# A change to a kernel

A Trainium2 kernel in raw Bass. Each change is traced through the code before it is run; then its result is given, and at the end why.

## The inputs

From the reference program:

~~~python
D_MODEL = 1024
BATCH = 1
SEQ = 512
DEPTH = 1
DEC_BATCH = 1
DEC_SEQ = 32
PAST_LEN = 256
CHUNK = 64
GMLP_CHUNK = 128
GMLP_GROUPS = 8
WIDTH_A = D_MODEL
GMLP_HEAD = WIDTH_A // GMLP_GROUPS
WIDTH_B = D_MODEL
CONV_WIDTH = 3
D_FF = ((8 * D_MODEL // 3 + 255) // 256) * 256
EPS = 1e-6
SPLITS = (WIDTH_A, WIDTH_A, WIDTH_B, WIDTH_B, WIDTH_B, D_MODEL, D_MODEL)
IN_COLS = sum(SPLITS)
SPLIT_IDX = tuple(int(i) for i in np.cumsum(SPLITS)[:-1])
kernel_name = "hybrid_gmlp_shortconv_streaming_step"
_drawn_inputs = setup_inputs
def setup_inputs(seed: int = 0) -> dict:
    key = jax.random.key(seed)
    ks = jax.random.split(key, 20)
    f32 = jnp.float32
    def nrm(k, shape, scale):
        return jax.random.normal(k, shape, f32) * scale
    return {
        "x_prompt": nrm(ks[0], (BATCH, SEQ, D_MODEL), 1.0),
        "x_sample": nrm(ks[1], (DEC_BATCH, DEC_SEQ, D_MODEL), 1.0),
        "state_conv": nrm(ks[2], (DEPTH, DEC_BATCH, CONV_WIDTH - 1, WIDTH_B), 1.0),
        "norm_mix": 1.0 + nrm(ks[3], (DEPTH, D_MODEL), 0.02),
        "w_in": nrm(ks[4], (DEPTH, D_MODEL, IN_COLS), D_MODEL ** -0.5),
        "gmlp_ln_g": 1.0 + nrm(ks[5], (DEPTH, WIDTH_A), 0.02),
        "gmlp_ln_b": nrm(ks[6], (DEPTH, WIDTH_A), 0.02),
        "w_s": nrm(ks[7], (DEPTH, GMLP_GROUPS, GMLP_CHUNK, GMLP_CHUNK), GMLP_CHUNK ** -0.5),
        "b_s": 1.0 + nrm(ks[8], (DEPTH, GMLP_GROUPS, GMLP_CHUNK), 0.02),
        "conv_w": nrm(ks[9], (DEPTH, CONV_WIDTH, WIDTH_B), CONV_WIDTH ** -0.5),
        "w_pa": nrm(ks[10], (DEPTH, WIDTH_A, D_MODEL), WIDTH_A ** -0.5),
        "w_pb": nrm(ks[11], (DEPTH, WIDTH_B, D_MODEL), WIDTH_B ** -0.5),
        "w_o": nrm(ks[12], (DEPTH, D_MODEL, D_MODEL), 0.5 * D_MODEL ** -0.5),
        "norm_ffn": 1.0 + nrm(ks[13], (DEPTH, D_MODEL), 0.02),
        "w_gate": nrm(ks[14], (DEPTH, D_MODEL, D_FF), D_MODEL ** -0.5),
        "w_up": nrm(ks[15], (DEPTH, D_MODEL, D_FF), D_MODEL ** -0.5),
        "w_down": nrm(ks[16], (DEPTH, D_FF, D_MODEL), 0.5 * D_FF ** -0.5),
        "norm_final": 1.0 + nrm(ks[17], (D_MODEL,), 0.02),
    }
def setup_inputs(seed=0):
    import zlib
    import numpy as np
    out = dict(_drawn_inputs(seed))
    spreads = {}
    factors = {'gmlp_ln_g': 20.011,
     'gmlp_ln_b': 20.207,
     'b_s': 21.651,
     'norm_ffn': 6.997,
     'norm_final': 23.437,
     'state_conv': 3.262}
    for name, (base, spread) in spreads.items():
        noise = np.random.default_rng([zlib.crc32(name.encode()), seed]).standard_normal(out[name].shape)
        drawn = base * np.exp(spread * noise) if base else spread * noise
        out[name] = __import__('jax').numpy.asarray(drawn.astype(out[name].dtype))
    for name, factor in factors.items():
        out[name] = (out[name] * factor).astype(out[name].dtype)
    return out
~~~

## The kernel

This version passes the check below. Parts that the changes do not touch are left out, as marked.

~~~python
from contextlib import ExitStack
import concourse.bass as bass
from concourse import mybir
F32 = mybir.dt.float32
F32R = mybir.dt.float32r
ALU = mybir.AluOpType
ACT = mybir.ActivationFunctionType
P = 128
EPS = 1e-6
PHASES = {
    "v": (1, 4, 2),
    "mix": (4, 4, 2),
# ... lines 13 to 23 left out
XFORMS = 7
# ... lines 25 to 37 left out
class Phase:
# ... lines 39 to 45 left out
    def unit(self, j, s):
        return self.unit0 + s + self.units * j
    def loads(self, j, s):
        return (self.load0 + s) // 2 + 1 + self.units // 2 * j
    def tile(self, j, s, i=0):
        return self.tile0 + s * self.per_unit + i + self.units * self.per_unit * j
# ... lines 52 to 55 left out
    def out_before(self, j, s, i=0):
        p = self.pair(s, i)
        return self.taken[p] + self.in_iter(p, s) + self.in_iter(p, self.units) * j
def make_phases():
    unit, load, tile, taken, made = 0, 0, 0, [0, 0], {}
    for name in PHASES:
        ph = made[name] = Phase(name, unit, load, tile, tuple(taken))
        unit += ph.iters * ph.units if ph.per_unit else 0
        load += ph.iters * ph.units
        tile += ph.iters * ph.units * ph.per_unit
        for p in range(2):
            taken[p] += ph.in_iter(p, ph.units) * ph.iters
    return made
def trunk_kernel(nc, x_prompt, x_sample, state_conv, norm_mix, w_in, ln_g, ln_b, w_s, b_s, conv_w,
                 w_pa, w_pb, w_o, norm_ffn, w_gate, w_up, w_down, norm_final,
                 y_prompt, y_sample, conv_prompt, conv_sample, v_sample):
    D = w_in.shape[1]
    NP, NS = x_prompt.shape[1], x_sample.shape[1]
    N = NP + NS
    HALF = N // 2
    KD = D // P
    NF = 2 * w_gate.shape[0]
    NF1 = 2 * PHASES["ffn_1"][0]
    NF2 = NF - NF1
    CH = NP // P
    ROWS = [P] * CH + [NS]
    UNIT = KD * 2 * P
# ... lines 83 to 88 stand in the diff
    H0 = XFORMS * KQ * HALF // N
    ACT_BLOCKS = max(3 * KD, H0 + NF1)
    Q1 = 2 * PHASES["ffn_1"][0]
    Q2 = 2 * PHASES["ffn_2"][0]
    ph = make_phases()
    ctx = ExitStack()
    with ctx:
        start = (nc.sbuf_base + 63) // 64 * 64
        place = [start]
        def sb(name, shape, dt=F32, at=None):
            size = 4
            for n in shape[1:]:
                size *= n
            off = place[0] if at is None else at
            t = nc.alloc_sbuf_tensor_at(name, shape, dt, offset=off)
            if at is None:
                place[0] = off + (size + 31) // 32 * 32
            return t, off
        w_raw, _ = sb("w_raw", [P, 2, UNIT])
        w_hi, w_hi_at = sb("w_hi", [P, 2, UNIT], F32R)
        w_lo, w_lo_at = sb("w_lo", [P, 2, UNIT], F32R)
        act_hi, hi_at = sb("act_hi", [P, ACT_BLOCKS, N], F32R)
        act_lo, lo_at = sb("act_lo", [P, ACT_BLOCKS, N], F32R)
        XN, B0, A0, M0 = 0, KD, 2 * KD, 2 * KD
        resid, resid_at = sb("resid", [P, KD, N])
        tok, tok_at = sb("tok", [P, CH + 1, D])
        wsbs, wsbs_at = sb("wsbs", [P, 2, D])
        v_stage, _ = sb("v_stage", [P, CH + 1, P])
        ident, _ = sb("ident", [P, P])
        ones, _ = sb("ones", [P, P])
# ... lines 119 to 134 left out
        msq, _ = sb("msq", [P, CH + 1])
        root, _ = sb("root", [P, CH + 1])
        rstd, _ = sb("rstd", [P, CH + 1])
        newton, _ = sb("newton", [P, CH + 1])
        assert place[0] <= nc.sbuf_usable_end
        g1_rows, _ = sb("g1_rows", [KD, P], at=hi_at + A0 * N * 4)
        lng_rows, _ = sb("lng_rows", [NS, D], at=hi_at + A0 * N * 4 + 4 * D)
        lnb_rows, _ = sb("lnb_rows", [NS, D], at=hi_at + A0 * N * 4 + 8 * D)
        ws_in, _ = sb("ws_in", [P, KD, P], at=hi_at + A0 * N * 4 + 12 * D)
        r_diag_x, _ = sb("r_diag_x", [P, CH + 1, P], at=lo_at + A0 * N * 4)
        junk, _ = sb("junk", [P, D], at=lo_at + A0 * N * 4 + 8 * D)
        gelu_v, _ = sb("gelu_v", [P, 2, N], at=lo_at + A0 * N * 4 + 12 * D)
        v_out, _ = sb("v_out", [NS, D], at=lo_at + A0 * N * 4 + 12 * D)
        xf_hi, _ = sb("xf_hi", [P, XFORMS, KQ, HALF], F32R, at=hi_at)
        xf_lo, _ = sb("xf_lo", [P, XFORMS, KQ, HALF], F32R, at=lo_at)
        assert XFORMS * KQ * HALF * 4 <= H0 * N * 4
        f_hi = w_hi[:].rearrange("p s n -> p (s n)")[:, 0:NPROD * QUAD].rearrange("p (f n) -> p f n", f=NPROD)
        f_lo = w_lo[:].rearrange("p s n -> p (s n)")[:, 0:NPROD * QUAD].rearrange("p (f n) -> p f n", f=NPROD)
        y_tok, _ = sb("y_tok", [P, CH + 1, D], at=hi_at)
        gf_all, _ = sb("gf_all", [P, D], at=lo_at)
        y_sq, _ = sb("y_sq", [P, 2, N], at=lo_at + 4 * D)
        y_sum, _ = sb("y_sum", [P, N], at=lo_at + 4 * D + 8 * N)
        x_last, _ = sb("x_last", [P, 2, N], at=lo_at + 4 * D + 12 * N)
# ... lines 158 to 165 left out
        r_all, _ = sb("r_all", [P, N], at=tok_at + 4 * N)
        gate_sb, _ = sb("gate_sb", [P, 2, N], at=tok_at + 8 * N)
        up_sb, _ = sb("up_sb", [P, 2, N], at=tok_at + 16 * N)
# ... lines 169 to 182 left out
        ps_main = ctx.enter_context(nc.psum_tensor("ps_main", [P, 2, 2, 512], F32))
        ps_t = ctx.enter_context(nc.psum_tensor("ps_t", [P, 2, 512], F32))
        ps_g = ctx.enter_context(nc.psum_tensor("ps_g", [P, 2, 512], F32))
# ... lines 186 to 191 left out
        def sem(name):
            return ctx.enter_context(nc.semaphore(name))
# ... lines 194 to 205 left out
        lo_ready = sem("lo_ready")
        first_hi = sem("first_hi")
        first_lo = sem("first_lo")
        tile_half = sem("tile_half")
        dve_out = [sem(f"dve_out{p}") for p in range(2)]
# ... lines 211 to 222 left out
        msq_done = sem("msq_done")
        root_done = sem("root_done")
# ... lines 225 to 272 left out
        rstd_ready = sem("rstd_ready")
        y_turned = sem("y_turned")
        y_in_tok = sem("y_in_tok")
        ysq_done = sem("ysq_done")
        ysum_done = sem("ysum_done")
        ysums_turned = sem("ysums_turned")
        y_ready = sem("y_ready")
# ... lines 280 to 290 left out
        def _(sp):
            def row_blocks(w, rows, n, width):
                return w[0, rows, bass.ds(width * n, width)].rearrange("(k p) n -> p k n", p=P)
            def slot_free(p, j, s):
                sp.wait_ge(raw_loaded[s % 2], 16)
                sp.wait_ge(lo_ready, p.unit(j, s) - 2)
            def load(p, j, s, w, n):
                slot_free(p, j, s)
                dst = w_raw[:, s % 2, :].rearrange("p (k n) -> p k n", k=KD)
                sp.dma_start(dst, row_blocks(w, slice(0, D), n, 2 * P)).then_inc(raw_loaded[s % 2], 16)
            def load_quads(p, j, s, q, w, n):
                sp.wait_ge(raw_loaded[s % 2], 16)
                if q is None:
                    sp.wait_ge(lo_ready, p.unit0 + s - 2)
                else:
                    sp.wait_ge(form_lo, NPROD * (q - 2) + NPROD - 1)
                src = w[bass.ds(n, 1)].rearrange("a p m -> (a p) m")
                sp.dma_start(w_raw[:, s % 2, :], src).then_inc(raw_loaded[s % 2], 16)
# ... lines 309 to 314 left out
            def load_down(p, j, s, row, blocks, q=None):
# ... lines 316 to 320 left out
                dst = w_raw[:, s % 2, 0:blocks * P].rearrange("p (k n) -> p k n", k=blocks)
                src = row_blocks(w_down, slice(row, row + blocks * P), 2 * j + s, P)
                sp.dma_start(dst, src).then_inc(raw_loaded[s % 2], 16)
            def x_rows(c):
                return x_prompt[0, c * P:(c + 1) * P, :] if c < CH else x_sample[0]
            def load_x(c):
                sp.dma_start(tok[0:ROWS[c], c, :], x_rows(c)).then_inc(x_loaded[c], 16)
# ... lines 328 to 332 left out
            for n, done in ((0, raw_loaded[0]), (1, first_loaded)):
                dst = w_raw[:, 0, n * UNIT // 2:(n + 1) * UNIT // 2].rearrange("p (k n) -> p k n", k=KD // 2)
                sp.dma_start(dst, row_blocks(w_in, slice(n * D // 2, (n + 1) * D // 2), V0, 2 * P)).then_inc(done, 16)
# ... lines 336 to 338 left out
            dst = w_raw[:, 1, :].rearrange("p (k n) -> p k n", k=KD)
            sp.dma_start(dst, row_blocks(w_in, slice(0, D), V0 + 1, 2 * P)).then_inc(raw_loaded[1], 16)
            r = 0
            for src, n in ((state_conv[0, 0].rearrange("w (m c) -> (w m) c", c=P), 2 * KD),
# ... lines 343 to 346 left out
                sp.dma_start(rows64[r:r + n, :], src).then_inc(rows_loaded, 16)
                r += n
            sp.dma_start(ws_in[:], w_s[0].rearrange("g i j -> i g j")).then_inc(ws_loaded, 16)
            sp.dma_start(bs_all[:].rearrange("p g i -> p (g i)"),
                         b_s.rearrange("a g i -> a (g i)").to_broadcast((P, D))).then_inc(bs_loaded, 16)
            sp.dma_start(lng_rows[:], ln_g[0:1, :].to_broadcast((NS, D))).then_inc(ln_loaded, 16)
            sp.dma_start(lnb_rows[:], ln_b[0:1, :].to_broadcast((NS, D))).then_inc(ln_loaded, 16)
            sp.wait_ge(first_lo, 2)
            sp.dma_start(w_raw[:, 0, :].rearrange("p (k n) -> p k n", k=KD),
                         row_blocks(w_in, slice(0, D), V0 + 2, 2 * P)).then_inc(raw_loaded[0], 16)
# ... lines 357 to 393 left out
            sp.dma_start(gf_all[:], norm_final.rearrange("(a d) -> a d", a=1).to_broadcast((P, D))).then_inc(gf_loaded, 16)
# ... lines 395 to 398 left out
            for c in range(CH + 1):
                if c in ACT_Y:
                    sp.wait_ge(y_ready_act, ACT_Y.index(c) + 1)
                else:
                    sp.wait_ge(y_ready, c + 1 - sum(a < c for a in ACT_Y))
                dst = y_prompt[0, c * P:(c + 1) * P, :] if c < CH else y_sample[0]
                sp.dma_start(dst, y_tok[0:ROWS[c], c, :]).then_inc(stored, 16)
# ... lines 406 to 408 left out
        def _(pe):
            def product_half(p, j, s, i, h, blocks, x0, width, ready=None):
# ... lines 411 to 413 left out
                for k in range(blocks):
# ... lines 415 to 417 left out
                    whi = w_hi[:, s % 2, at:at + P]
                    wlo = w_lo[:, s % 2, at:at + P]
                    xhi, xlo = act_hi[:, x0 + k, tok_h], act_lo[:, x0 + k, tok_h]
# ... lines 421 to 423 left out
                last.then_inc(tile_half, 1)
            def pair_free(p, j, s, i):
                pair = p.pair(s, i)
                if p.name != "v" or s:
                    pe.wait_ge(dve_out[pair], p.out_before(j, s, i))
            def unit(p, j, s, x0, blocks=KD, ready=None, behind={}):
                pe.wait_ge(lo_ready, p.unit(j, s))
                for i in range(p.per_unit):
                    pair_free(p, j, s, i)
                    for h in p.halves(i):
                        product_half(p, j, s, i, h, blocks, x0, 2 * P if p.per_unit == 2 else P,
                                     ready if i == 0 and s == 0 else None)
                        if (i, h) in behind:
                            behind[i, h]()
# ... lines 438 to 441 left out
            def turn_tokens(out, src):
                for c in range(CH + 1):
                    dst = out[0:P, 0, c * P:(c + 1) * P] if c < CH else out[0:NS, 1, 0:P]
                    last = pe.transpose(dst, src[:, c * P:c * P + ROWS[c]], ident[:, :])
                return last
            def spread(diag, ready, chunks, done):
                pe.wait_ge(ready, chunks)
                for c in range(CH + 1):
                    n = ROWS[c]
                    dst = ps_g[:, 0, c * P:(c + 1) * P] if c < CH else ps_g[:, 1, 0:NS]
# ... lines 452 to 455 left out
            pe.transpose(ps_main[:, 1, 0, 0:KD], g1_rows[:, :], ident[0:KD, 0:KD]).then_inc(g1_turned, 1)
            for c in range(CH + 1):
# ... lines 458 to 460 left out
                turn_blocks(x_blocks[c], tok[:, c, :], ROWS[c]).then_inc(x_turned, 1)
# ... lines 462 to 481 left out
            for t in range(1, 2 * pv.units):
                s, i = divmod(t, 2)
                if i == 0:
                    pe.wait_ge(lo_ready, s)
# ... lines 486 to 490 left out
                if t == 1:
                    pe.wait_ge(rows_loaded, 80)
                    pe.wait_ge(rx_ready, 1)
                    pe.transpose(ps_g[:, 0, 0:8 * KD], rows64[:, :], ident[0:8 * KD, 0:8 * KD]).then_inc(rows_turned, 1)
# ... lines 495 to 527 left out
            pe.transpose(ps_t[0:4 * KD, 0, 0:P], states[:].rearrange("p w m -> p (w m)"), ident[:, :]).then_inc(states_turned, 1)
# ... lines 529 to 539 left out
            for j in range(2):
                for s in range(2):
                    unit(p, j, s, M0, ready=lambda k, h: pe.wait_ge(m_ready, 2 * k + h + 1))
# ... lines 543 to 549 left out
            def seven(q, s, first=False, behind={}, bank_c=None):
                for f, (_, _, x, bank) in enumerate(PRODUCTS):
# ... lines 552 to 559 left out
                    if f == 5 and bank_c is not None:
                        pe.wait_ge(dve_out[1], bank_c)
# ... lines 562 to 566 left out
                    for k in range(KQ):
                        if first:
                            pe.wait_ge(xf_ready, NPROD * k + X_ORDER.index(x) + 1)
                        whi, wlo = f_hi[:, f, k * P:(k + 1) * P], f_lo[:, f, k * P:(k + 1) * P]
                        xhi, xlo = xf_hi[:, x, k, :], xf_lo[:, x, k, :]
                        pe.matmul(out, whi, xhi, start=opens and k == 0, stop=False, skip_group_check=not opens)
                        pe.matmul(out, whi, xlo, start=False, stop=False, skip_group_check=not opens)
                        last = pe.matmul(out, wlo, xhi, start=False, stop=k == KQ - 1, skip_group_check=not opens)
                    last.then_inc(form_used, 1)
                    if f in behind:
                        behind[f]()
            pe.wait_ge(states_ready, 1)
            pe.wait_ge(dve_out[0], ph["ffn_1"].taken[0])
            seven(0, 0, first=True, behind={4: norm_sums}, bank_c=ph["ffn_1"].taken[1] - 1)
            pe.wait_ge(dve_out[1], ph["ffn_1"].taken[1])
            seven(1, 1, behind={1: lambda: spread(r_diag, diag_ready, CH + 1, r_turned)})
# ... lines 583 to 592 left out
            unit(p, 0, 0, H0, NF1, ready=down_ready(0))
            pe.wait_ge(quad_out, 4 * (Q1 - 1) + 4)
            unit(p, 0, 1, H0, NF1)
            with pe.Fori(1, 4) as j:
                for s in range(2):
                    unit(p, j, s, H0, NF1)
            pe.wait_ge(dve_out[0], ph["ffn_2"].taken[0])
            seven(Q1, 0, bank_c=ph["ffn_2"].taken[1])
            seven(Q1 + 1, 1)
            with pe.Fori(1, NF2 // 2) as j:
                seven(Q1 + 2 * j, 0)
                seven(Q1 + 2 * j + 1, 1)
            p = ph["down_2"]
            def down(j, s, ready=None):
                unit(p, j, s, H0, NF2, ready=ready)
            def turn_y(j, s):
                pe.wait_ge(dve_out[s], p.out_before(j, s) + 2)
                turn_tokens(ps_misc[s], x_last[:, s, :]).then_inc(y_turned, 1)
            pe.wait_ge(quad_out, 4 * (Q1 + Q2 - 2) + 4)
            down(0, 0, ready=down_ready(NF1))
            pe.wait_ge(quad_out, 4 * (Q1 + Q2 - 1) + 4)
            with pe.Fori(0, 3) as j:
                down(j, 1)
# ... lines 616 to 632 stand in the diff
                slot = (s + 1) % 2
                act.wait_ge(raw_loaded[slot], 16 * p.loads(j, s + 1))
                wait(act, tile_half, 2 * p.tile(j, s))
                if norm:
                    hi_times_norm(slot, range(KD)).then_inc(hi_ready, 1)
                else:
                    act.copy(w_hi[:, slot, :], w_raw[:, slot, :]).then_inc(hi_ready, 1)
            def hi_times_norm(slot, blocks):
                for k in blocks:
                    at = slice(k * 2 * P, (k + 1) * 2 * P)
                    last = act.activation(w_hi[:, slot, at], w_raw[:, slot, at], ACT.Copy,
                                          scale=g1_cols[:, k:k + 1])
                return last
            act.wait_ge(stats_set, 4)
            act.activation(junk[:, 0:1], sumsq[:, 0:1], ACT.Sqrt).then_inc(squares_done, 1)
            act.wait_ge(g1_turned, 1)
            act.copy(g1_cols[:], ps_main[:, 1, 0, 0:KD]).then_inc(g1_ready, 1)
            act.wait_ge(g1_ready, 1)
            def take_x(c):
                act.wait_ge(x_turned, c + 1)
                act.copy(act_hi[:, XN:XN + KD, c * P:c * P + ROWS[c]],
                         x_blocks[c][:, :, 0:ROWS[c]]).then_inc(x_hi, 1)
            def first_unit(n, loaded):
                act.wait_ge(loaded, 16)
                hi_times_norm(0, range(n * KD // 2, (n + 1) * KD // 2)).then_inc(first_hi, 1)
            def squares(c):
                n = ROWS[c]
                act.wait_ge(x_loaded[c], 16)
                act.wait_ge(squares_done, c + 1)
                act.activation(junk[0:n, :], tok[0:n, c, :], ACT.Square,
# ... lines 663 to 673 left out
            act.wait_ge(msq_done, 1)
            act.activation(root[:], msq[:], ACT.Sqrt).then_inc(root_done, 1)
            p = ph["v"]
            for t in range(2 * p.units):
                s, i = divmod(t, 2)
                if i == 0:
                    split_hi(p, 0, s, norm=True)
                act.wait_ge(dve_out[i], p.out_before(0, s, i) + 2)
                act.activation(gelu_v[:, i, :], gelu_v[:, i, :], ACT.Gelu).then_inc(gelu_done, 1)
                if t == 1:
                    act.wait_ge(rows_turned, 1)
                    act.copy(cols64[:], ps_g[:, 0, 0:8 * KD]).then_inc(cols_ready, 1)
# ... lines 686 to 689 left out
            def mix(j):
                split_hi(p, j, 0, norm=True)
                if isinstance(j, int):
                    act.wait_ge(msq_done, 2)
                    act.activation(root[:], msq[:], ACT.Sqrt).then_inc(root_done, 1)
# ... lines 695 to 697 left out
                for i in range(2):
                    act.wait_ge(dve_out[i], p.out_before(j, 3, i) + 2)
# ... lines 700 to 703 left out
            def sigmoids(p, j):
                split_hi(p, j, 0)
                for i in range(2):
                    act.wait_ge(dve_out[i], p.out_before(j, 0, i) + 2)
# ... lines 708 to 734 left out
            def turned_hi(n, out, src, x):
                act.activation(out, src, ACT.Copy, scale=cols64[:, 5 * KD + x:5 * KD + x + 1]).then_inc(xf_split, 1)
            def take_out(n):
                j, s = divmod(n, 2)
                lo, hi = n, n + KQ
                act.wait_ge(dve_out[0], p.out_before(j, s, 0) + 2)
# ... lines 741 to 745 left out
                act.activation(squared[:, 0, :], resid[:, lo, :], ACT.Square).then_inc(sq_done, 1)
                act.wait_ge(dve_out[1], p.out_before(j, s, 1) + 1)
# ... lines 748 to 755 left out
                act.wait_ge(dve_out[1], p.out_before(j, s, 1) + 2)
# ... lines 757 to 759 left out
                act.activation(squared[:, 1, :], resid[:, hi, :], ACT.Square).then_inc(sq_done, 1)
                act.wait_ge(xsum_made, 4 * n + 4)
                act.copy(xf_hi[:, S4, n, :], xsum[:, 3, :]).then_inc(xf_split, 1)
            def first_forms(p, q, j, s):
                act.wait_ge(raw_loaded[0], 16 * ph["ffn_1" if q == 0 else "ffn_2"].loads(0, 0))
                act.wait_ge(tile_half, 2 * p.tile(j, s))
                for f in range(4):
                    form(q, 0, f)
            def rest_of_forms(p, q):
                act.wait_ge(tile_half, 2 * p.tile(p.iters, 0))
# ... lines 770 to 783 left out
            def h_high(j, i, n):
                act.wait_ge(h_made, n)
                act.copy(act_hi[:, H0 + 2 * j + i, :], up_sb[:, i, :]).then_inc(h_hi, 1)
            def seven(p, q, j, s, others={}, next_down=None):
                for f in range(NPROD):
# ... lines 789 to 792 left out
                    if next_down is None:
# ... lines 794 to 800 left out
            def gate_up(p, j, q, pairs, hidden=True, last=None, root_first=None):
                seven(p, q, j, 0, {0: lambda: h_high(j - 1, 1, pairs - 1), 2: lambda: h_high(j - 1, 0, pairs)} if hidden else
                      {} if root_first is None else {4: root_first})
                seven(p, q + 1, j, 1, {1: lambda: silu(pairs + 1, 1), 3: lambda: silu(pairs + 2, 0)}, last)
            def down_hi(p):
                def run():
                    act.wait_ge(raw_loaded[0], 16 * p.loads(0, 0))
                    act.copy(w_hi[:, 0, 0:(NF1 if p.name == "down_1" else NF2) * P],
                             w_raw[:, 0, 0:(NF1 if p.name == "down_1" else NF2) * P]).then_inc(hi_ready, 1)
                return run
            def root_of_squares():
                act.wait_ge(msq_done, 3)
                act.activation(root[:], msq[:], ACT.Sqrt).then_inc(root_done, 1)
# ... lines 814 to 821 left out
            def split_down(p, j, s, blocks):
                slot = (s + 1) % 2
                act.wait_ge(raw_loaded[slot], 16 * p.loads(j, s + 1))
                wait(act, tile_half, 2 * p.tile(j, s))
                act.copy(w_hi[:, slot, 0:blocks * P], w_raw[:, slot, 0:blocks * P]).then_inc(hi_ready, 1)
            ffn(ph["ffn_1"], 0, root_of_squares)
            p = ph["down_1"]
            with act.Fori(0, 3) as j:
                split_down(p, j, 0, NF1)
                split_down(p, j, 1, NF1)
            split_down(p, 3, 0, NF1)
            first_forms(p, Q1, 3, 1)
            rest_of_forms(p, Q1)
            ffn(ph["ffn_2"], Q1)
            p = ph["down_2"]
            def y_squares(j, s, first=False):
                act.wait_ge(dve_out[s], p.out_before(j, s) + 2)
                if not first:
                    act.wait_ge(ysum_done, 2 * j + s)
                act.activation(y_sq[:, s, :], x_last[:, s, :], ACT.Square).then_inc(ysq_done, 1)
            act.wait_ge(silu_done, NF)
            act.activation(root[:, 0:1], msq[:, 0:1], ACT.Sqrt).then_inc(root_done, 1)
            split_down(p, 0, 0, NF2)
            split_down(p, 0, 1, NF2)
            y_squares(0, 0, first=True)
            split_down(p, 1, 0, NF2)
            y_squares(0, 1, first=True)
            with act.Fori(1, 3) as j:
                split_down(p, j, 1, NF2)
                y_squares(j, 0)
# ... lines 852 to 863 stand in the diff
            steps = [0]
            def link(ins):
                steps[0] += 1
                ins.then_inc(dve_step, 1)
# ... lines 868 to 885 stand in the diff
                if norm:
                    lo_times_norm(slot, range(KD)).then_inc(lo_ready, 1)
                else:
                    dve.tensor_tensor(w_lo[:, slot, :], w_raw[:, slot, :], fbits(w_hi[:, slot, :]),
                                      ALU.subtract).then_inc(lo_ready, 1)
            def lo_times_norm(slot, blocks):
                for k in blocks:
                    at = slice(k * 2 * P, (k + 1) * 2 * P)
                    last = dve.scalar_tensor_tensor(w_lo[:, slot, at], w_raw[:, slot, at], g1_cols[:, k:k + 1],
                                                    fbits(w_hi[:, slot, at]), ALU.mult, ALU.subtract)
                return last
            def take_times_r(p, j, s, i, out, r):
                done(p, j, s, i)
                dve.tensor_tensor(halves(out), ps_main[:, i, :, 0:HALF], halves(r[:]),
                                  ALU.mult).then_inc(dve_out[i], 2)
            def psum_half(p, s, i, h, a=0, b=HALF):
                return ps_main[:, p.pair(s, i), h, a:b]
            def done(p, j, s, i, h=1):
                dve.wait_ge(tile_half, 2 * p.tile(j, s, i) + h + 1)
            def take_x(c):
                dve.wait_ge(x_hi, c + 1)
                cols = slice(c * P, c * P + ROWS[c])
                dve.tensor_tensor(act_lo[:, XN:XN + KD, cols], x_blocks[c][:, :, 0:ROWS[c]],
                                  fbits(act_hi[:, XN:XN + KD, cols]), ALU.subtract).then_inc(x_ready, 1)
# ... lines 910 to 920 left out
            def diagonals(diag, signal):
                for c in range(CH + 1):
                    n = ROWS[c]
                    dve.tensor_scalar(diag[0:n, c, 0:n], ident[0:n, 0:n], rstd[0:n, c:c + 1], None,
                                      ALU.mult).then_inc(signal, 1)
            dve.wait_ge(squares_done, CH + 2)
            dve.tensor_scalar(msq[:], sumsq[:], 1.0 / D, EPS, ALU.mult, ALU.add).then_inc(msq_done, 1)
            inverse_root(1)
            diagonals(r_diag_x, x_diag)
            split_lo(ph["v"], 0, 0, norm=True)
            dve.wait_ge(rx_spread, 1)
            dve.tensor_copy(r_x[:, 0:NP], ps_g[:, 0, :])
            dve.tensor_copy(r_x[:, NP:N], ps_g[:, 1, 0:NS]).then_inc(rx_ready, 1)
            dve.wait_ge(rx_ready, 1)
            dve.tensor_tensor(r_x2[:], r_x[:], r_x[:], ALU.mult).then_inc(rx_ready, 1)
            dve.wait_ge(rx_ready, 2)
            p = ph["v"]
            def take_v(t):
# ... lines 939 to 941 left out
                dve.tensor_copy(tok[0:NS, CH, t * P:(t + 1) * P], ps_misc[t % 2][0:NS, 1, 0:P]).then_inc(v_in_tok, 1)
            def v_stats(part):
                dve.wait_ge(v_in_tok, KD // 2 * (part + 1))
                for c in range(CH + 1):
                    n = ROWS[c]
                    last = dve.bn_stats(stats[0:n, c, part, :], tok[0:n, c, part * D // 2:(part + 1) * D // 2])
# ... lines 948 to 969 left out
            dve.tensor_scalar(msq[:], meanvar[:, :, 1], EPS, None, ALU.add).then_inc(msq_done, 1)
            inverse_root(2)
            for c in range(CH + 1):
                n = ROWS[c]
                dve.tensor_scalar(tok[0:n, c, :], tok[0:n, c, :], meanvar[0:n, c, 0:1], rstd[0:n, c:c + 1],
                                  ALU.subtract, ALU.mult).then_inc(v_centred, 1)
            take_times_r(mix, 0, 0, 1, c_sb[:, 1, :], r_x2)
            def sample_rows():
                dve.wait_ge(ln_loaded, 32)
                dve.wait_ge(v_centred, CH + 1)
                dve.tensor_tensor(v_out[:], tok[0:NS, CH, :], lng_rows[:], ALU.mult).then_inc(v_rows, 1)
                dve.wait_ge(v_rows, 1)
                dve.tensor_tensor(v_out[:], v_out[:], lnb_rows[:], ALU.add).then_inc(v_rows, 1)
            def add_bias():
                dve.wait_ge(ws_summed, 1)
                for g in range(KD):
                    dve.scalar_tensor_tensor(bs_all[:, g, :], ps_blocks[0][:, g, :], cols64[:, 7 * KD + g:7 * KD + g + 1],
                                             bs_all[:, g, :], ALU.mult, ALU.add).then_inc(bias_ready, 1)
                dve.wait_ge(bias_ready, KD)
            p = mix
            def split_block(x, block, signal):
                link(dve.tensor_copy(act_hi[:, block, :], x))
                dve.tensor_tensor(act_lo[:, block, :], x, fbits(act_hi[:, block, :]), ALU.subtract).then_inc(signal, 1)
            def col(n, m):
                return cols64[:, bass.ds(n * KD + m, 1)]
            def convolve(j, i):
# ... lines 996 to 998 left out
                dve.wait_ge(dve_out[i], p.out_before(j, 1, i))
# ... lines 1000 to 1002 left out
                dve.tensor_tensor(xc[:, NP + 4:N + 4], c[:, NP:N], psum_half(p, 1, i, 1, H1P),
                                  ALU.mult).then_inc(dve_out[i], 2)
                dve.wait_ge(dve_out[i], p.out_before(j, 2, i))
# ... lines 1006 to 1011 left out
            def times_b(j, i):
# ... lines 1013 to 1018 left out
                dve.tensor_tensor(prod[:, NP:N], y[:, NP + 2:CV], psum_half(p, 2, i, 1, H1P),
                                  ALU.mult).then_inc(dve_out[i], 2)
                dve.wait_ge(dve_out[i], p.out_before(j, 3, i))
                link(dve.tensor_tensor(prod[:], prod[:], r_x[:], ALU.mult))
                split_block(prod[:], B0 + 2 * j + i, b_ready)
            def gate_u(j, i):
# ... lines 1025 to 1035 left out
                dve.scalar_tensor_tensor(prod[:, NP:N], ps_g[:, 1, 0:NS], col(6, g), bias[:, 0:NS],
                                         ALU.mult, ALU.add).then_inc(gate_out, 1)
# ... lines 1038 to 1075 left out
            with dve.Fori(0, 4) as j:
                take_times_r(p, j, 0, 0, sig[:, 0, :], r_x)
                take_times_r(p, j, 0, 1, sig[:, 1, :], r_x)
                for i in range(2):
                    dve.tensor_tensor(resid[:, 2 * j + i, :], fbits(act_hi[:, XN + 2 * j + i, :]),
                                      fbits(act_lo[:, XN + 2 * j + i, :]), ALU.add).then_inc(resid_ready, 1)
                split_lo(p, j, 1, norm=True)
                for i in range(2):
                    done(p, j, 1, i)
                    dve.wait_ge(sig_done, 2 * j + i + 1)
                    dve.tensor_tensor(halves(m_a[:, 2 * j + i, :]), halves(sig[:, i, :]),
                                      ps_main[:, i, :, 0:HALF], ALU.mult).then_inc(dve_out[i], 2)
# ... lines 1088 to 1091 left out
            def merge_b(j, first=False, last=False):
# ... lines 1093 to 1098 left out
                for i in range(2):
                    dve.wait_ge(sig_done, KD + 2 * j + i + 1)
                    for h in range(2):
                        cols = slice(h * HALF, (h + 1) * HALF)
                        x, block = sig[:, i, cols], M0 + 2 * j + i
                        done(p, j, 1, i, h)
                        dve.tensor_tensor(x, x, psum_half(p, 1, i, h), ALU.mult).then_inc(dve_out[i], 1)
                        dve.wait_ge(dve_out[i], p.out_before(j, 1, i) + h + 1)
# ... lines 1107 to 1116 left out
            def sums_of_b(q, s, n):
                raw = w_raw[:, s, :].rearrange("p (f n) -> p f n", f=4)
                if n == 0:
                    wait(dve, form_lo, NPROD * q)
                    dve.tensor_tensor(w_sums[:, 0:2, :], raw[:, B11:B11 + 2, :], raw[:, B12:B12 + 2, :],
                                      ALU.add).then_inc(w_summed, 1)
                else:
                    dve.wait_ge(w_summed, 3 * q + n)
                    dve.tensor_tensor(w_sums[:, n + 1, :], w_sums[:, 0 if n == 1 else 2, :], raw[:, B22 if n == 1 else B21, :],
                                      ALU.add).then_inc(w_summed, 1)
            def form(q, s, f):
                kind, n, _, _ = PRODUCTS[f]
                src = w_raw[:, s, n * QUAD:(n + 1) * QUAD] if kind == "raw" else w_sums[:, n, :]
                dve.wait_ge(form_hi, NPROD * q + f + 1)
                dve.tensor_tensor(f_lo[:, f, :], src, fbits(f_hi[:, f, :]), ALU.subtract).then_inc(form_lo, 1)
# ... lines 1132 to 1136 left out
            def add_out(n, i, h):
                j, s = divmod(n, 2)
                x = resid[:, n + KQ * i, h * HALF:(h + 1) * HALF]
                dve.wait_ge(tile_half, 2 * p.tile(j, s, i) + p.halves(i).index(h) + 1)
                dve.tensor_tensor(x, x, psum_half(p, s, i, h), ALU.add).then_inc(dve_out[i], 1)
            def x_low(n, x, src):
                dve.wait_ge(xf_split, NPROD * n + X_ORDER.index(x) + 1)
                dve.tensor_tensor(xf_lo[:, x, n, :], src, fbits(xf_hi[:, x, n, :]), ALU.subtract).then_inc(xf_ready, 1)
            def add_squares(n, i):
                dve.wait_ge(sq_done, 2 * n + i + 1)
                dve.wait_ge(sum_done, 2 * n + i + 1)
                dve.tensor_tensor(sq_sum[:], sq_sum[:], squared[:, i, :], ALU.add).then_inc(sum_done, 1)
            def take_out(n):
# ... lines 1150 to 1163 left out
                dve.scalar_tensor_tensor(s2, s1, -1.0, x11, ALU.mult, ALU.subtract).then_inc(xsum_made, 1)
# ... lines 1165 to 1170 left out
                dve.scalar_tensor_tensor(s4, x12, -1.0, s2, ALU.mult, ALU.subtract).then_inc(xsum_made, 1)
# ... lines 1172 to 1191 left out
            def norm_of_x():
                dve.wait_ge(sums_turned, 1)
                sums = ps_g[:, 1, HALF:HALF + CH + 1]
                dve.tensor_scalar(msq[:, 0:CH], sums[:, 0:CH], 1.0 / D, EPS, ALU.mult, ALU.add)
                dve.tensor_scalar(msq[0:NS, CH:CH + 1], sums[0:NS, CH:CH + 1], 1.0 / D, EPS,
                                  ALU.mult, ALU.add).then_inc(msq_done, 1)
                inverse_root(3)
                diagonals(r_diag, diag_ready)
            def r_of_x():
                dve.wait_ge(r_turned, 1)
                dve.tensor_copy(r_all[:, 0:NP], ps_g[:, 0, :])
                dve.tensor_copy(r_all[:, NP:N], ps_g[:, 1, 0:NS]).then_inc(r_ready, 1)
# ... lines 1204 to 1212 left out
            def first_sums(q, s, out):
                dve.wait_ge(form_used, NPROD * q + 6)
                dve.tensor_tensor(out[:, 0, 0:HALF], parts[s][0], banks[s][BANK_C], ALU.add).then_inc(quad_out, 1)
            def scale_second(q, out, by, done):
                dve.wait_ge(quad_out, 4 * q + 2)
                dve.tensor_tensor(out[:, 1, :], out[:, 1, :], by, ALU.mult).then_inc(done, 1)
            def scale_first(q, s, out, by, done):
                dve.wait_ge(form_used, NPROD * q + 7)
                dve.tensor_tensor(out[:, 0, HALF:N], banks[s][BANK_A], by[:, HALF:N], ALU.mult).then_inc(quad_out, 1)
                dve.wait_ge(quad_out, 4 * q + 3)
                dve.tensor_tensor(out[:, 0, 0:HALF], out[:, 0, 0:HALF], by[:, 0:HALF], ALU.mult).then_inc(done, 1)
# ... lines 1224 to 1284 left out
            def split_down(p, j, slot, blocks):
                dve.wait_ge(hi_ready, p.unit0 if j is None else p.unit(j, 1 if slot else 2))
                dve.tensor_tensor(w_lo[:, slot, 0:blocks * P], w_raw[:, slot, 0:blocks * P],
                                  fbits(w_hi[:, slot, 0:blocks * P]), ALU.subtract).then_inc(lo_ready, 1)
            def ffn(p, q0, down, first=False):
# ... lines 1290 to 1296 left out
                up(p, j, q0 + 2 * j + 1, q0 + 2 * j, last=down)
# ... lines 1298 to 1302 left out
            def add_down(j, s):
                x = resid[:, 2 * j + s, :]
                done(p, j, s, 0)
                dve.tensor_tensor(halves(up_sb[:, s, :]), ps_main[:, s, :, 0:HALF], halves(r_all[:]),
                                  ALU.mult).then_inc(dve_out[s], 2)
                dve.wait_ge(dve_out[s], p.out_before(j, s) + 2)
                dve.tensor_tensor(x, x, up_sb[:, s, :], ALU.add)
# ... lines 1310 to 1323 left out
            def take_x2(j, s, first=False):
                if not first:
                    dve.wait_ge(ysq_done, 2 * j + s - 1)
                for h in range(2):
                    cols = slice(h * HALF, (h + 1) * HALF)
                    done(p, j, s, 0, h)
                    link(dve.tensor_tensor(up_sb[:, s, cols], psum_half(p, s, 0, h), r_all[:, cols], ALU.mult))
                    dve.tensor_tensor(x_last[:, s, cols], resid[:, 2 * j + s, cols], up_sb[:, s, cols],
                                      ALU.add).then_inc(dve_out[s], 1)
            def take_y(j, s):
                m = 2 * j + s
                dve.wait_ge(y_turned, m + 1)
                gf = gf_all[:, bass.ds(P * m, P)]
                dve.tensor_tensor(y_tok[:, 0:CH, bass.ds(P * m, P)], ps_misc[s][:, 0, :].rearrange("p (c n) -> p c n", c=CH),
                                  gf.rearrange("p (a n) -> p a n", a=1).to_broadcast((P, CH, P)), ALU.mult)
                dve.tensor_tensor(y_tok[0:NS, CH, bass.ds(P * m, P)], ps_misc[s][0:NS, 1, 0:P], gf[0:NS],
                                  ALU.mult).then_inc(y_in_tok, 1)
            dve.wait_ge(gf_loaded, 16)
            per_pass = 4
            split_down(p, 0, 1, NF2)
            take_x2(0, 0, first=True)
            split_down(p, 0, 0, NF2)
            take_x2(0, 1, first=True)
            take_y(0, 0)
            split_down(p, 1, 1, NF2)
            take_x2(1, 0)
            take_y(0, 1)
            before = steps[0]
            with dve.Fori(1, 3) as j:
                loop(j, 1, before, per_pass)
                split_down(p, j, 0, NF2)
                take_x2(j, 1)
                take_y(j, 0)
                split_down(p, j + 1, 1, NF2)
# ... lines 1358 to 1377 stand in the diff
            pool.memset(msq[:], 1.0).then_inc(stats_set, 1)
            pool.memset(root[:], 1.0).then_inc(stats_set, 1)
            pool.memset(rstd[:], 1.0).then_inc(stats_set, 1)
            pool.memset(ident[:], 0.0).then_inc(zero_set, 1)
            pool.memset(ones[:], 1.0).then_inc(consts_ready, 1)
            pool.wait_ge(zero_set, 1)
            pool.affine_select(out=ident[:], in_=ident[:], compare_op=ALU.not_equal, fill=1.0, base=0,
                               pattern=[[-1, P]], channel_multiplier=1).then_inc(consts_ready, 1)
            pool.memset(meanvar[:], 1.0).then_inc(pads_ready, 1)
            pool.memset(xc[:, 0:2], 0.0).then_inc(pads_ready, 1)
            pool.wait_ge(ws_copied, 1)
            pool.affine_select(out=ws_t[:], in_=ws_t[:], compare_op=ALU.is_ge, fill=0.0, base=0,
                               pattern=[[0, KD], [1, P]], channel_multiplier=-1).then_inc(ws_ready, 1)
            def stage(g):
                pool.tensor_copy(v_stage[:, 0:CH, :], tok[:, 0:CH, bass.ds(P * g, P)])
                pool.tensor_copy(v_stage[0:NS, CH, :], tok[0:NS, CH, bass.ds(P * g, P)])
                pool.tensor_copy(ws_stage[:], ws_t[:, g, :]).then_inc(staged, 1)
            pool.wait_ge(v_centred, CH + 1)
            pool.wait_ge(ws_ready, 1)
            stage(0)
            with pool.Fori(1, KD) as g:
                pool.wait_ge(gated, g)
                pool.wait_ge(staged, g)
                stage(g)
# ... lines 1402 to 1405 left out
            pool.memset(y_sum[:], 0.0).then_inc(ysum_done, 1)
            def add_y(m, slot):
                pool.wait_ge(ysq_done, m + 1)
                pool.wait_ge(ysum_done, m + 1)
                pool.tensor_tensor(y_sum[:], y_sum[:], y_sq[:, slot, :], ALU.add).then_inc(ysum_done, 1)
# ... lines 1411 to 1425 left out
def kernel(**inputs):
# ... lines 1427 to 1438 left out
    for i, shape in enumerate(outs):
# ... lines 1440 to 1443 left out
~~~

## The check

Each version is built for the chip and then run in the instruction-level simulator with its race detector on. The run must end, and the outputs must be finite and agree with the reference within bounds. A version can fail by a data race, a semaphore race, a deadlock, NaN or inf, wrong values, a read of memory that it has not written, or a refusal by the build. The simulator fills memory that was never written with NaN and refuses most reads of bytes that still belong to an earlier tile.

## Change 1, to the kernel above

~~~diff
--- before.py
+++ after.py
@@ -83,6 +83,8 @@
     XC = N + 4
     CV = XC - 2
     ACT_Y = (1, 3)
+    LAST = (slice(0, 2 * P), slice(2 * P, N))
+    LAST_CHUNKS = ((0, 1), (2, 3, 4))
     H1P = NP - HALF
     KQ = KD // 2
     QUAD = KQ * P
@@ -616,17 +618,38 @@
                 turn_y(j, 0)
                 down(j + 1, 0)
                 turn_y(j, 1)
-            down(3, 1)
-            turn_y(3, 0)
-            turn_y(3, 1)
-            pe.wait_ge(ysum_done, KD)
-            pe.wait_ge(ysq_done, KD)
-            for c in range(CH + 1):
-                n = ROWS[c]
-                out = ps_main[0:n, 0, 0, c:c + 1]
-                pe.matmul(out, y_sum[:, c * P:c * P + n], ones[:, 0:1], start=True, stop=False)
-                last = pe.matmul(out, y_sq[:, 1, c * P:c * P + n], ones[:, 0:1], start=False, stop=True)
-            last.then_inc(ysums_turned, 1)
+            pe.wait_ge(lo_ready, p.unit(3, 1))
+            pair_free(p, 3, 1, 0)
+            def last_block(part, behind):
+                tokens, out = LAST[part], ps_main[:, 1, part, 0:LAST[part].stop - LAST[part].start]
+                for k in range(NF2):
+                    whi, wlo = w_hi[:, 1, k * P:(k + 1) * P], w_lo[:, 1, k * P:(k + 1) * P]
+                    xhi, xlo = act_hi[:, H0 + k, tokens], act_lo[:, H0 + k, tokens]
+                    pe.matmul(out, whi, xhi, start=(k == 0), stop=False)
+                    pe.matmul(out, whi, xlo, start=False, stop=False)
+                    last = pe.matmul(out, wlo, xhi, start=False, stop=(k == NF2 - 1))
+                    if k in behind:
+                        behind[k]()
+                last.then_inc(tile_half, 1)
+            def turn_last(part):
+                pe.wait_ge(dve_out[1], p.out_before(3, 1) + part + 1)
+                for c in LAST_CHUNKS[part]:
+                    dst = ps_g[0:P, 0, c * P:(c + 1) * P] if c < CH else ps_g[0:NS, 1, 0:P]
+                    last = pe.transpose(dst, x_last[:, 1, c * P:c * P + ROWS[c]], ident[:, :])
+                last.then_inc(y_turned, 1)
+            def last_sums(part):
+                pe.wait_ge(ysum_done, KD)
+                pe.wait_ge(ysq_done, KD + part)
+                for c in LAST_CHUNKS[part]:
+                    n = ROWS[c]
+                    out = ps_main[0:n, 0, part, c:c + 1]
+                    pe.matmul(out, y_sum[:, c * P:c * P + n], ones[:, 0:1], start=True, stop=False)
+                    last = pe.matmul(out, y_sq[:, 1, c * P:c * P + n], ones[:, 0:1], start=False, stop=True)
+                last.then_inc(ysums_turned, 1)
+            last_block(0, {0: lambda: turn_y(3, 0)})
+            last_block(1, {3: lambda: turn_last(0), 4: lambda: last_sums(0)})
+            turn_last(1)
+            last_sums(1)
         @block.scalar
         def _(act):
             def split_hi(p, j, s, norm=False):
@@ -852,12 +875,15 @@
                 split_down(p, j + 1, 0, NF2)
                 y_squares(j, 1)
             y_squares(3, 0)
-            y_squares(3, 1)
-            act.wait_ge(msq_done, 4)
-            act.activation(root[:], msq[:], ACT.Sqrt).then_inc(root_done, 1)
-            act.wait_ge(y_in_tok, KD)
-            act.wait_ge(rstd_ready, 1)
-            for c in ACT_Y:
+            act.wait_ge(ysum_done, KD - 1)
+            for part, (tokens, chunks) in enumerate(zip(LAST, LAST_CHUNKS)):
+                act.wait_ge(dve_out[1], p.out_before(3, 1) + part + 1)
+                act.activation(y_sq[:, 1, tokens], x_last[:, 1, tokens], ACT.Square).then_inc(ysq_done, 1)
+                act.wait_ge(msq_done, 4 + part)
+                act.activation(root[:, chunks[0]:chunks[-1] + 1], msq[:, chunks[0]:chunks[-1] + 1], ACT.Sqrt).then_inc(root_done, 1)
+                act.wait_ge(y_in_tok, KD + part)
+                act.wait_ge(rstd_ready, part + 1)
+                c = ACT_Y[part]
                 act.activation(y_tok[:, c, :], y_tok[:, c, :], ACT.Copy, scale=rstd[:, c:c + 1]).then_inc(y_ready_act, 1)
         @block.vector
         def _(dve):
@@ -868,18 +894,13 @@
                 dve.wait_ge(dve_step, steps[0])
             def loop(j, first, before, count):
                 steps[0] = before + count * (j - first)
-            def inverse_root(norm, last=None):
+            def inverse_root(norm):
                 x, r, t = msq[:], rstd[:], newton[:]
                 dve.wait_ge(root_done, norm)
                 link(dve.reciprocal(r, root[:]))
                 link(dve.tensor_tensor(t, x, r, ALU.mult))
                 link(dve.scalar_tensor_tensor(t, t, -0.5, r, ALU.mult, ALU.mult))
-                end = dve.scalar_tensor_tensor(r, t, 1.5, r, ALU.add, ALU.mult)
-                if last is None:
-                    link(end)
-                else:
-                    end.then_inc(last, 1)
-                    dve.wait_ge(last, 1)
+                link(dve.scalar_tensor_tensor(r, t, 1.5, r, ALU.add, ALU.mult))
             def split_lo(p, j, s, norm=False):
                 slot = (s + 1) % 2
                 dve.wait_ge(hi_ready, p.unit(j, s + 1))
@@ -1358,20 +1379,50 @@
                 take_x2(j + 1, 0)
                 take_y(j, 1)
             steps[0] = before + 2 * per_pass
-            take_x2(3, 1)
             take_y(3, 0)
-            take_y(3, 1)
-            dve.wait_ge(ysums_turned, 1)
-            sums = ps_main[:, 0, 0, :]
-            dve.tensor_scalar(msq[:, 0:CH], sums[:, 0:CH], 1.0 / D, EPS, ALU.mult, ALU.add)
-            dve.tensor_scalar(msq[0:NS, CH:CH + 1], sums[0:NS, CH:CH + 1], 1.0 / D, EPS,
-                              ALU.mult, ALU.add).then_inc(msq_done, 1)
-            inverse_root(5, last=rstd_ready)
-            for c in range(CH + 1):
-                if c not in ACT_Y:
-                    n = ROWS[c]
-                    dve.tensor_scalar(y_tok[0:n, c, :], y_tok[0:n, c, :], rstd[0:n, c:c + 1], None,
-                                      ALU.mult).then_inc(y_ready, 1)
+            dve.wait_ge(ysq_done, 2 * 3 + 1 - 1)
+            def take_last_x(part):
+                tokens = LAST[part]
+                dve.wait_ge(tile_half, 2 * p.tile(3, 1) + part + 1)
+                link(dve.tensor_tensor(up_sb[:, 1, tokens], ps_main[:, 1, part, 0:tokens.stop - tokens.start], r_all[:, tokens], ALU.mult))
+                dve.tensor_tensor(x_last[:, 1, tokens], resid[:, KD - 1, tokens], up_sb[:, 1, tokens],
+                                  ALU.add).then_inc(dve_out[1], 1)
+            def take_last_y(part):
+                dve.wait_ge(y_turned, KD + part)
+                gf = gf_all[:, D - P:D]
+                n = 2 * P
+                dst, src = y_tok[:, 2 * part:2 * part + 2, D - P:D], ps_g[:, 0, n * part:n * (part + 1)]
+                last = dve.tensor_tensor(dst, src.rearrange("p (c n) -> p c n", c=2),
+                                         gf.rearrange("p (a n) -> p a n", a=1).to_broadcast((P, 2, P)), ALU.mult)
+                if part:
+                    last = dve.tensor_tensor(y_tok[0:NS, CH, D - P:D], ps_g[0:NS, 1, 0:P], gf[0:NS], ALU.mult)
+                last.then_inc(y_in_tok, 1)
+            def last_norm(part):
+                chunks = LAST_CHUNKS[part]
+                full = slice(chunks[0], min(chunks[-1] + 1, CH))
+                dve.wait_ge(ysums_turned, part + 1)
+                sums = ps_main[:, 0, part, :]
+                last = dve.tensor_scalar(msq[:, full], sums[:, full], 1.0 / D, EPS, ALU.mult, ALU.add)
+                if part:
+                    last = dve.tensor_scalar(msq[0:NS, CH:CH + 1], sums[0:NS, CH:CH + 1], 1.0 / D, EPS, ALU.mult, ALU.add)
+                last.then_inc(msq_done, 1)
+                cols = slice(chunks[0], chunks[-1] + 1)
+                x, r, t = msq[:, cols], rstd[:, cols], newton[:, cols]
+                dve.wait_ge(root_done, 5 + part)
+                link(dve.reciprocal(r, root[:, cols]))
+                link(dve.tensor_tensor(t, x, r, ALU.mult))
+                link(dve.scalar_tensor_tensor(t, t, -0.5, r, ALU.mult, ALU.mult))
+                dve.scalar_tensor_tensor(r, t, 1.5, r, ALU.add, ALU.mult).then_inc(rstd_ready, 1)
+                dve.wait_ge(rstd_ready, part + 1)
+                for c in chunks:
+                    if c not in ACT_Y:
+                        n = ROWS[c]
+                        dve.tensor_scalar(y_tok[0:n, c, :], y_tok[0:n, c, :], rstd[0:n, c:c + 1], None,
+                                          ALU.mult).then_inc(y_ready, 1)
+            for part in range(2):
+                take_last_x(part)
+                take_last_y(part)
+                last_norm(part)
         @block.gpsimd
         def _(pool):
             pool.memset(sumsq[:], 1.0).then_inc(stats_set, 1)
~~~

### Trace

1. Hunks in order.
- Constants: `LAST` = tokens 0:256 and 256:544 (N = 544). `LAST_CHUNKS` = chunks (0,1) and (2,3,4).
- PE tail: `down(3,1)`, two `turn_y` calls and the sums become `last_block`, `turn_last` and `last_sums`. They touch `ps_main[:,1,part]`, `ps_g`, `ps_main[:,0,part]`, `tile_half`, `y_turned` and `ysums_turned`.
- ACT tail: square, root and scaling run per part. They touch `ysq_done`, `root_done`, `y_ready_act`.
- `inverse_root` loses its `last` argument.
- DVE tail: `take_last_x`, `take_last_y` and `last_norm` run per part. They touch `dve_out[1]`, `y_in_tok`, `msq_done`, `rstd_ready`, `y_ready`.

2. Is `last_block` the same product as `unit(p,3,1,...)`? It keeps `pe.wait_ge(lo_ready, p.unit(3, 1))` and `pair_free(p, 3, 1, 0)`. The weight slot is 1, as s % 2 gives. Blocks are H0+k for k < NF2. Widths 256 and 288 fit a 512-column bank. Part 0 goes to bank (1,0) and part 1 to bank (1,1). Each opens with start at k=0 and stops at k=NF2-1, and each increments `tile_half` once, so the tile's total of two is kept. The `behind` keys 3 and 4 need NF2 > 4. NF is 22 and the value of NF1 is in a left-out line. ACT_BLOCKS is max(24, 14+NF1), and NF1 of about 10 or 12 leaves at least 10, but this rests on an unseen line.

3. Can the work placed inside an open accumulation disturb it? The Trainium skill's PSUM page says a first matmul clears bits over its own 2 KiB bank only. In block 0 the intruder is `turn_y(3, 0)`, into `ps_misc[0]`. In block 1 the intruders are `turn_last(0)` into `ps_g` and `last_sums(0)` into bank (0,0). The open banks are (1,0) and (1,1). The definition of `ps_misc` is left out; its [2,512] indexing during the v phase, when both `ps_main` pairs are busy, points to `ps_t` and `ps_g`. No shared bank shows.

4. PSUM reuse against DVE.
- Bank (1,0) is read by `take_last_x(0)` while PE writes (1,1): different banks.
- Bank (0,0) in `last_sums(0)`: the last reader is `take_x2(3,0)`. PE has passed `dve_out[0] >= out_before(3,0)+2` inside `turn_y(3,0)`. Closed; the same wait covers bank (0,1).
- `ps_g` in `turn_last(0)`: earlier readers are `take_y(2,1)` and possibly `take_y(3,0)`. Both precede `take_last_x(0)` on DVE, whose increment PE waits for. Safe whichever way `ps_misc` is ordered.
- `turn_last(1)` writes columns 256:512 of `ps_g` bank 0, the bank that `take_last_y(0)` reads. Can they collide? `turn_last(1)` waits for `out_before(3,1)+2`, raised by `take_last_x(1)`. DVE issues that after `take_last_y(0)` and `last_norm(0)`, and `last_norm(0)` has gone through several waited links by then. Ordered.

5. Semaphore values.
- `y_turned`: m = 0..6 gives 7, `turn_last` gives 8 and 9. DVE waits 8 and 9.
- `ysq_done`: 7 after `y_squares(3,0)`, then 8 and 9. PE waits `KD + part` = 8 and 9.
- `ysum_done`: the memset gives 1, and adds for m = 0..6 give 8. PE waits 8. ACT waits 7 before overwriting `y_sq[:,1]`, which is after m = 5 was added, and m = 5 was the last occupant of slot 1. The Pool loop's end is left out but unchanged, and the removed code waited for the same 8.
- `msq_done`: three earlier, then 4 and 5; ACT waits 4 and 5.
- `root_done`: 1, 2, 3, the one-column warm-up 4, then 5 and 6; DVE waits 5 and 6.
- `rstd_ready`: 1, 2. `y_in_tok`: 7 from `take_y`, then 8, 9; ACT waits 8, 9.
- `y_ready`: chunk 0 gives 1, chunk 2 gives 2, chunk 4 gives 3. SP waits 1, 2, 3 for those chunks. `y_ready_act`: chunk 1 then chunk 3, as SP expects.

6. Is there a cycle? PE finishes block 0. DVE does `take_y(3,0)` (needs y_turned 7, raised at k=0 of block 0), then `take_last_x(0)`. PE passes k=3 of block 1 and transposes. ACT squares part 0, reaching 8, needing only `dve_out[1]` and ysum 7. PE at k=4 gets ysum 8: Pool's m = 6 add needs ysq 7, which ACT raised before part 0. DVE gets ysums 1 and raises msq 4; ACT raises root 5; DVE raises rstd 1. ACT scales chunk 1. Meanwhile PE ends block 1, and part 1 repeats with nothing waiting backwards. No cycle.

7. DVE hazards in the tail. `x_last[:,1]` is overwritten by `take_last_x(0)`. Its readers were ACT (m = 5), closed by `dve.wait_ge(ysq_done, 2 * 3 + 1 - 1)` = 6, and PE `turn_y(2,1)`, closed by `take_y(2,1)` waiting y_turned 6. `up_sb` to `x_last` goes through `link`. The step counter after the loop is `before + 2 * per_pass`, with four links per pass from two `take_x2` calls, so later links count correctly. The skill warns that DVE's drain does not protect a read-after-write. From `msq` to its use in `t` there is the chain msq_done, ACT, root_done. `rstd` is closed by the `rstd_ready` wait. `y_tok` written in `take_last_y` is read after several waited later DVE completions.

8. Are the per-part slices complete and written? Part 0: `full` = 0:2, sums columns 0 and 1 in bank (0,0), all 128 rows. Part 1: `full` = 2:4, plus column 4 rows 0:32 in bank (0,1). The root reads `msq[:, 2:5]`; rows 32:128 of column 4 hold finite earlier values from the memset or a full-tile norm. `take_last_y` covers chunks 0:2, then 2:4 plus the sample rows. ACT scaling chunk 1 while DVE handles chunks 0 and 2:4 touches disjoint bytes. `root` and `newton` are sliced by the same columns.

9. Aliases. `y_tok` at `hi_at` takes 20480 bytes; `act_hi` blocks from H0 = 14 start at 14 × 2176 = 30464. In `act_lo`, `x_last` ends at 4096 + 20 × 544 = 14976, also below 30464. Block 1 still reading activations while `y_tok` is scaled is therefore harmless.

10. Operand rules. Each DVE tensor op has one PSUM input; the transposes keep the old shapes; the 2 × 128 broadcast is the old form with 2 in place of CH. The `inverse_root` calls printed pass no `last`; nothing printed still uses it.

11. Weighing. No fault was met. The riskiest new access is `turn_last(1)` writing the bank that `take_last_y(0)` reads, closed by `pe.wait_ge(dve_out[1], p.out_before(3, 1) + part + 1)` together with DVE's order. What remains is the unseen value of NF1 and the `ps_misc` definition. The forecast is a pass.

Verdict before the run: it passes the check (chance of passing: 88 in 100).

### Result

The version passed the check. It also gave the right result on a Trainium2 chip.

## Why change 1 passed

A near version failed with a data race:

~~~text
RaceCondition: Single-core race (core 0)
WRITE(msq_73) without proper synchronization with prior op READ(msq_73) which is Activation instruction #646, but this WRITE is only synchronized with Activation instructions through #645.
Prior Instruction I-5348 : ACT Activation wait:S[msq_done]>=3 out=[dt.float32@root_74_set:[[5, 128], [1, 2]]] in=[dt.float32@msq_73_set:[[5, 128], [1, 2]], 0, 1, 0] func=ActivationFunctionType.Sqrt  update:S[root_done]++1
[cut]
~~~

From that version to this one:

~~~diff
--- before.py
+++ after.py
@@ -880,5 +880,5 @@
                 act.wait_ge(dve_out[1], p.out_before(3, 1) + part + 1)
                 act.activation(y_sq[:, 1, tokens], x_last[:, 1, tokens], ACT.Square).then_inc(ysq_done, 1)
-                act.wait_ge(msq_done, 3 + part)
+                act.wait_ge(msq_done, 4 + part)
                 act.activation(root[:, chunks[0]:chunks[-1] + 1], msq[:, chunks[0]:chunks[-1] + 1], ACT.Sqrt).then_inc(root_done, 1)
                 act.wait_ge(y_in_tok, KD + part)
~~~

The easiest place to break is the handshake over `msq` now that the last norm runs in two parts. Before the tail `msq_done` already stands at 3, one from each earlier norm. In the passing code `act.wait_ge(msq_done, 4 + part)` waits for 4 and then 5, so each Sqrt follows its own `tensor_scalar` write. Its `root_done` increment, 5 and then 6, then releases DVE at `dve.wait_ge(root_done, 5 + part)`.

The near version waited on `3 + part`. Value 3 was met long before, so the part 0 Sqrt could read two columns of `msq` before `last_norm(0)` wrote them. The message shows exactly that reader: wait `msq_done>=3`, a two-column output in `root`, update `root_done`. The write it reports has no order after Activation #646; it is likely the part 0 `tensor_scalar`, since the message does not print the writer's line. By the same code, part 1 would wait for 4, which part 0 raises, one norm too early; that pair is not run.

The rule comes from the message and the code: a wait that alone orders a read after a write must name a count that cannot be reached before the intended producer completes.

The trace in hindsight. Step 5 decided it, with `msq_done` "three earlier, then 4 and 5" and `root_done` reaching 5 and 6; step 7 added the chain from `msq` through ACT back to DVE. Recounting confirms these, and also `ysum_done` 8, `ysq_done` 7 to 9, `y_turned` 7 to 9, and the ends at 20480 and 14976 bytes below 30464. Step 2 rested on the unseen size of NF1, and steps 3 and 4 on the left-out definition of `ps_misc`. The result settles that neither brings a failure in the simulator, and the chip run gave the right result, though neither prints the definitions.

To carry over. When a one-shot norm or reduction is split into parts that reuse counting semaphores, recount each wait from the value the earlier phases left, and check that only that part's own producer can raise it to the awaited number.
